# A change to a kernel

A Trainium2 kernel in raw Bass. Each change is traced through the code before it is run; then its result is given, and at the end why.

## The inputs

From the reference program:

~~~python
D_MODEL = 1024
BATCH = 1
SEQ = 256
DEPTH = 2
MLA_HEADS = 8
MLA_Q_LORA = 512
MLA_KV_LORA = 256
MLA_NOPE = 128
MLA_ROPE = 64
MLA_V = 128
ROPE_THETA = 10000.0
DIFF_HEADS = 8
DIFF_HEAD_DIM = 64
D_FF_DENSE = 2816
N_EXPERTS = 8
TOP_K = 2
D_FF_EXPERT = 3584
Q_BLOCK = 128
EPS = 1e-6
N_DENSE = (DEPTH + 1) // 2
N_MOE = DEPTH // 2
W_CQ = MLA_Q_LORA
W_CKV = MLA_KV_LORA
W_KR = MLA_ROPE
W_DQ = DIFF_HEADS * 2 * DIFF_HEAD_DIM
W_DK = DIFF_HEADS * 2 * DIFF_HEAD_DIM
W_DV = DIFF_HEADS * 2 * DIFF_HEAD_DIM
D_IN = W_CQ + W_CKV + W_KR + W_DQ + W_DK + W_DV
MLA_OUT = MLA_HEADS * MLA_V
DIFF_OUT = DIFF_HEADS * 2 * DIFF_HEAD_DIM
kernel_name = "hybrid_mla_diffattn_gated_moe_encoder"
~~~

The reference program's inputs, by name, type and shape:

~~~text
x: float32 [1, 256, 1024]
positions: int32 [1, 256]
attn_norm_g: float32 [2, 1024]
w_in: float32 [2, 1024, 3904]
w_gate: float32 [2, 1024, 2048]
mla_q_norm_g: float32 [2, 512]
mla_kv_norm_g: float32 [2, 256]
mla_w_uq: float32 [2, 512, 1536]
mla_w_ukv: float32 [2, 256, 2048]
mla_qn_nope_g: float32 [2, 128]
mla_qn_rope_g: float32 [2, 64]
mla_kn_nope_g: float32 [2, 128]
mla_kn_rope_g: float32 [2, 64]
diff_qn_g: float32 [2, 64]
diff_kn_g: float32 [2, 64]
diff_lam_q1: float32 [2, 64]
diff_lam_k1: float32 [2, 64]
diff_lam_q2: float32 [2, 64]
diff_lam_k2: float32 [2, 64]
diff_subln_g: float32 [2, 128]
w_branch_a: float32 [2, 1024, 1024]
w_branch_b: float32 [2, 1024, 1024]
w_out: float32 [2, 1024, 1024]
ffn_norm_g: float32 [2, 1024]
dense_w_gate: float32 [1, 1024, 2816]
dense_w_up: float32 [1, 1024, 2816]
dense_w_down: float32 [1, 2816, 1024]
moe_w_router: float32 [1, 1024, 8]
moe_w_gate: float32 [1, 8, 1024, 3584]
moe_w_up: float32 [1, 8, 1024, 3584]
moe_w_down: float32 [1, 8, 3584, 1024]
~~~

## The kernel

This version passes the check below. Parts that the changes do not touch are left out, as marked.

~~~python
from contextlib import ExitStack
import numpy as np
import concourse.bass as bass
from concourse import mybir
F32 = mybir.dt.float32
F32R = mybir.dt.float32r
BF16 = mybir.dt.bfloat16
U32 = mybir.dt.uint32
I32 = mybir.dt.int32
ALU = mybir.AluOpType
ACT = mybir.ActivationFunctionType
AX = mybir.AxisListType
P = 128
T = 256
TT = T // P
D = 1024
DB = D // P
DEPTH = 2
# ... lines 19 to 22 left out
EPS = 1e-6
MLA_SCALE = float((128 + 64) ** -0.5)
DIFF_SCALE = float(64 ** -0.5)
EXPERTS = 8
EXP_CHUNKS = 3584 // 512
CAP = P
# ... lines 29 to 34 left out
def columns(*parts):
    at, n = {}, 0
    for name, width in parts:
        at[name] = (n, n + width)
# ... lines 39 to 45 stand in the diff
                          ("kn0", 8), ("kn1", 8), ("qn1", 8), ("dq1", 16), ("dk1", 16), ("ob", 16))
GROUP = dict(kv=256, kr=64, cq=512, dq0=64, dk0=64, qr=64, qn0=128, kn0=128, kn1=128, qn1=128, dq1=64, dk1=64, ob=128)
# ... lines 48 to 59 left out
PIECE = 2048
KV_WIDTH = KLB * P + ROPE
RAW, HIGH = 6, 4
# ... lines 63 to 70 left out
CHUNKS = ("kv", "cq", "dq0", "dk0", "qr", "qn0", "kn0", "kn1", "qn1", "dq1", "dk1")
# ... lines 72 to 77 left out
BANKS = ("proj0", "proj1", "proj2", "score0", "score1", "trans0", "trans1", "ctx")
def bank_table():
    jobs, used = {}, {b: 0 for b in BANKS}
    def put(l, bank, *names):
        for name in names:
            jobs[l, name] = (bank, used[bank])
            used[bank] += 1
    def turns(l, which):
        put(l, "trans0", which + "0")
        put(l, "score0", which + "1")
        put(l, "trans0", which + "2")
        put(l, "score1", which + "3")
    for l in range(DEPTH):
# ... lines 91 to 113 left out
        turned = ["KV", "cqa", "cqb", "KR", "dq0a", "dq0b", "dk0a", "dk0b", "qn0a", "qn0b", "qra", "qrb", "kn0a",
                  "kn0b", "kn1a", "kn1b"]
        for u in range(2 * HEADS):
            turned += [f"W{u}"] + {1: ["qn1a", "qn1b"], 3: ["dq1a", "dq1b"], 8: ["dk1a", "dk1b"]}.get(u, [])
        turned += ["ob0", "ob1", "ob2", "ob3", "m0", "m1", "m2", "m3"]
        for n, name in enumerate(turned):
# ... lines 120 to 127 stand in the diff
                    for t in range(TT):
                        put(l, f"proj{n % 3}", f"ff{m}{c}.{t}")
                        n += 1
                put(l, "trans0", *(f"h{c}.{j}" for j in range(2 if c < FF_CHUNKS - 1 else 1)))
            put(l, "score0", "acc0.0")
            put(l, "score1", "acc0.1")
# ... lines 134 to 140 stand in the diff
JOBS, MOE_START = bank_table()
GRAN = 2048
GRANS = EXPERTS * EXP_CHUNKS * 6
PER_EXPERT = EXP_CHUNKS * 6
WS, HS = 14, 6
EARLY = 3
def along(k, rnd, per_rnd, e=0, per_e=0):
    v = k
    for reg, per in ((rnd, per_rnd), (e, per_e)):
        v = v + reg * per if isinstance(reg, int) else reg * per + v
    return v
def first_round(rnd):
    return isinstance(rnd, int) and rnd == 0
def gran(k, rnd, e=0):
    return along(k, rnd, GRANS, e, PER_EXPERT)
def step_no(c, rnd, e=0):
    return along(c, rnd, EXPERTS * EXP_CHUNKS, e, EXP_CHUNKS)
def step_use(name, s, rnd, e=0):
    return step_no(MOE_START.get(name, 0) + s, rnd, e)
# ... lines 160 to 165 stand in the diff
    per_rnd, per_e = MOE_USES[bank]
    return along(MOE_START[bank] + k, rnd, per_rnd, e, per_e)
SBUF_AT = 16512
def build(nc, x_rows, pos_row, pos_col, const, gains, lam_vecs, w_pre, ffn_row, w_router, w_exp, out, h_rows, y_rows):
    with ExitStack() as ctx:
        def sem(name):
            return ctx.enter_context(nc.semaphore(name))
        def place(name, shape, at, dt=F32):
            return nc.alloc_sbuf_tensor_at(name, [P] + shape, dt, offset=at)
        top = [SBUF_AT]
        def keep(name, shape, dt=F32):
            t = place(name, shape, top[0], dt)
            n = 4
            for s in shape:
                n *= s
            top[0] += -(-n // 32) * 32
            return t
        cst = keep("cst", [CONST_COLS])
        gn = keep("gn", [DEPTH, GAIN_COLS])
# ... lines 185 to 187 left out
        eps = keep("eps", [1])
        mx, nmx, sums, rcp = (keep(n, [12]) for n in ("mx", "nmx", "sums", "rcp"))
# ... lines 190 to 195 stand in the diff
        cnt = keep("cnt", [EXPERTS + 8])
        nrnd = keep("nrnd", [1], I32)
        slots_of = keep("slots_of", [TT, EXPERTS + 2])
        wt = keep("wt", [TT, EXPERTS + 2])
        wr = keep("wr", [DB * EXPERTS])
# ... lines 201 to 203 left out
        selb = keep("selb", [TT * EXPERTS], BF16)
        x_tok = keep("x_tok", [TT, D])
        raw_at = [top[0] + n * 4 * PIECE for n in range(RAW)]
        raw = [keep(f"raw{n}", [PIECE]) for n in range(RAW)]
        low = [place(f"raw{n}_r", [PIECE], raw_at[n], F32R) for n in range(RAW)]
        high = [keep(f"hi{n}", [PIECE], F32R) for n in range(HIGH)]
        base = top[0]
        K = 1024
# ... lines 212 to 252 left out
        hT32 = place("hT32", [DB, T], base + 68 * K)
        grow = place("grow", [D], base + 32 * K)
        y_sent = place("y_sent", [D], base + 32 * K)
        y_hi = place("y_hi", [D], base + 32 * K, F32R)
        he_hi, he_lo = (place(n, [DB, CAP], base + at * K, F32R) for n, at in (("he_hi", 84), ("he_lo", 88)))
        hidT_hi, hidT_lo = (place(n, [4, CAP], base + at * K, F32R) for n, at in (("hidT_hi", 92), ("hidT_lo", 94)))
# ... lines 259 to 264 stand in the diff
        herow = place("herow", [D], base + 104 * K)
        y_lo = place("y_lo", [D], base + 108 * K, F32R)
        zeros = place("zeros", [D], base + 108 * K)
        junk_r = place("junk_r", [D], base + 84 * K, BF16)
        ps = {b: ctx.enter_context(nc.psum_tensor(f"ps_{b}", [P, 2 * T], F32)) for b in BANKS}
        full = {b: sem(f"{b}_full") for b in BANKS}
        free = {b: sem(f"{b}_free") for b in BANKS}
# ... lines 272 to 284 left out
        row_in = sem("row_in")
# ... lines 286 to 290 left out
        x_ready = sem("x_ready")
        xs_ready = sem("xs_ready")
        rsx_ready = sem("rsx_ready")
# ... lines 294 to 306 left out
        value = sem("value")
# ... lines 308 to 326 left out
        ff_hid = sem("ff_hid")
        ff_hi_ready = sem("ff_hi_ready")
# ... lines 329 to 334 stand in the diff
        route_exp_out = sem("route_exp_out")
        sel_ready = sem("sel_ready")
        rounds_ready = sem("rounds_ready")
        gather_ready = sem("gather_ready")
# ... lines 339 to 348 left out
        rows_gained = sem("rows_gained")
# ... lines 350 to 355 left out
        he_hi_ready = sem("he_hi_ready")
        he_ready = sem("he_ready")
# ... lines 358 to 362 left out
        def c_(name):
            a, b = CONST[name]
            return cst[:, a:b]
        def g_(l, name, j=0):
            a = GAIN[name][0] + j
            return gn[:, l, a:a + 1]
        def blk(ap, b, n=P):
            return ap[:, b * n:(b + 1) * n]
# ... lines 371 to 374 left out
        def zbuf_before(l, name):
# ... lines 376 to 378 left out
            before = CHUNKS[i % len(CHUNKS)]
            return JOBS[i // len(CHUNKS), "KR" if before == "kv" else before + "b"]
        def table(which, k, t, n, half=slice(0, ROPE)):
            ap = tabs[:, which, k, t, half]
            return ap.unsqueeze(1).broadcast_to((P, n, ap.shape[-1]))
        def groups(ap, g):
            return ap.rearrange("p (n g) -> p n g", g=g)
        def h_count(l, which, blocks):
            return (2 * l + which) * DB + blocks
        def x_count(l, which):
            return {(0, 0): 0, (0, 1): 4, (1, 0): 8, (1, 1): 12}[l, which]
# ... lines 390 to 447 left out
        def _(pe):
# ... lines 449 to 457 left out
            def take(bank, n):
                pe.wait_ge(free[bank], n + 1)
                return ps[bank]
            def open_(l, name):
                return take(*JOBS[l, name])
            def mm(o, lhsT, rhs, k, n):
                m = nc.tensor.matmul(o, lhsT, rhs, start=(k == 0), stop=(k == n - 1))
                if k < n - 1:
                    pay(m)
                return m
# ... lines 468 to 472 left out
            def product(l, job, g, t, x, k0, nk, w, c0=0, pitch=None, first=False, last=False, ends=False):
# ... lines 474 to 476 left out
                for j in range(nk):
                    c = j * (pitch or w) + c0
                    cols = slice(t * P, (t + 1) * P)
# ... lines 480 to 491 left out
            def turn(l, job, srcs):
                bank, n = JOBS[l, job]
                o = take(bank, n)
                for b, src in enumerate(srcs):
                    m = nc.tensor.transpose(o[:, b * P:(b + 1) * P], src, c_("ident"))
                    if b < len(srcs) - 1:
                        pay(m)
                m.then_inc(full[bank], 1)
            def warm(l, job, n):
                bank, k = JOBS[l, job]
                o = take(bank, k)
                for i in range(n):
                    m = nc.tensor.transpose(o[:, 0:P], c_("ident"), c_("ident"))
                    if i == n - 2:
                        m.then_inc(full[bank], 1)
                m.then_inc(free[bank], 1)
            def blocks_of(rows, blocks):
                return [rows[:, t, k * P:(k + 1) * P] for k in blocks for t in range(TT)]
            def turn_x(l, name, j):
                if l == 0 and name == "x":
                    pe.wait_ge(x_in[min(j, 2)], 16)
                elif j < 2:
                    pe.wait_ge(x_ready, x_count(l, 0 if name == "x" else 1) - 2)
# ... lines 515 to 520 stand in the diff
                elif z == "kr":
                    pe.wait_ge(rotated_k, l + 1)
# ... lines 523 to 527 left out
            def attention(l):
# ... lines 529 to 666 left out
                for u in range(1, last + 1):
# ... lines 668 to 675 left out
                    turned = {2: "qn1", 4: "dq1", 9: "dk1"}.get(u)
# ... lines 677 to 720 left out
                turn(l, "m3", blocks_of(merged, (6, 7)))
                out_(0, 1, 1)
# ... lines 723 to 731 stand in the diff
                    g = DENSE_AT + DENSE.index((m, c, part))
                    if t == 0:
# ... lines 734 to 783 left out
                down(c - 1, 1, (1,), (0, 1))
                turn_x(l + 1, "x", 0)
# ... lines 786 to 807 stand in the diff
                mm(o[:, 0:E], ranks[:, 0], selb[:, 0:E], 0, 1)
# ... lines 809 to 822 stand in the diff
                pe.wait_ge(herow_in, number)
                for half, bank in enumerate(("ctx", "trans1")):
                    o = take(bank, bank_value(bank))
# ... lines 826 to 828 left out
                    m.then_inc(full[bank], 1)
            def slot_columns(ready, value):
                pe.wait_ge(weights_ready, ready)
# ... lines 832 to 834 left out
                m.then_inc(full["proj2"], 1)
            def scatter_matrix(value):
# ... lines 837 to 839 left out
                m.then_inc(full["proj2"], 1)
            def combine(t, half, bank, value):
# ... lines 842 to 844 left out
                m.then_inc(full[bank], 1)
            def experts(rnd):
# ... lines 847 to 852 left out
                def granule(k, e):
                    pe.wait_ge(gran_lo, gran(k + 1, rnd, e))
# ... lines 855 to 866 stand in the diff
                            m.then_inc(gran_done, 1)
                    m.then_inc(full[f"proj{m_}"], 1)
# ... lines 869 to 871 left out
                def turn(s, e):
                    pe.wait_ge(hid_ready, step_use("hid", s + 1, rnd, e))
                    o = take("trans0", step_use("trans0", s, rnd, e))
                    for f in range(4):
                        m = nc.tensor.transpose(o[:, f * CAP:(f + 1) * CAP], hid_e[:, f * P:(f + 1) * P], c_("ident"))
                        if owed and f < 3:
                            m.then_inc(owed.pop(0), 1)
                    m.then_inc(full["trans0"], 1)
                def down(s, k0, e):
# ... lines 881 to 886 left out
                    for half in range(2):
# ... lines 888 to 890 left out
                        order = [(k, b) for k in range(2) for b in range(2)]
                        if half and c == EXP_CHUNKS - 1:
                            order = [(k, b) for b in range(2) for k in range(2)]
                        for k, b in order:
# ... lines 895 to 898 left out
                            if c == EXP_CHUNKS - 1 and f == 3:
                                m.then_inc(full[f"score{b}"], 1)
# ... lines 901 to 913 left out
                    if s:
                        down(s - 1, first_gran(s) + 4, e)
# ... lines 916 to 922 stand in the diff
                step(0, 0)
                if first_round(rnd):
# ... lines 925 to 936 left out
                pe.wait_ge(scatter_ready, along(1, rnd, 1))
# ... lines 938 to 956 left out
        def _(act):
            def fresh(bank, n):
                act.wait_ge(full[bank], n + 1)
                return ps[bank]
            def of(l, name):
                return fresh(*JOBS[l, name])
            def gave(l, name):
                act.drain().then_inc(free[JOBS[l, name][0]], 1)
            A = nc.scalar.activation
            exp_ln = "natural_log_exp_and_others"
# ... lines 967 to 1062 left out
            def attention(l):
# ... lines 1064 to 1223 left out
                def turned_merged(j):
                    o = of(l, f"m{j}")
                    A(two(mgT_hi, j), o[:], ACT.Copy).then_inc(mg_hi_ready, 1)
# ... lines 1227 to 1231 left out
                hi(at + 35)
                for n in range(36, 40):
# ... lines 1234 to 1239 stand in the diff
                turned_merged(3)
                if l == DEPTH - 1:
# ... lines 1242 to 1245 left out
                if l == DEPTH - 1:
                    for k in range(EARLY):
                        act.wait_ge(hi_used, PRE - HIGH + k + 1)
                        act.wait_ge(gran_full[k], 16)
                        A(w_hi[k][:], w_raw[k], ACT.Copy).then_inc(gran_hi, 1)
            def dense(l):
# ... lines 1252 to 1268 left out
                for c in range(FF_CHUNKS - 1):
# ... lines 1270 to 1278 left out
                    if c == 0:
                        act.wait_ge(rsx_ready, 2 * l + 2)
# ... lines 1281 to 1290 left out
                step("u", c, 0)
                step("d", c - 1, 0)
# ... lines 1293 to 1311 stand in the diff
                    A(he_hi[:, half * 4:half * 4 + 4].rearrange("p a b -> p (a b)"), o[:], ACT.Copy)\
                        .then_inc(he_hi_ready, 1)
            def scatter_matrix(value):
                o = fresh("proj2", value)
                A(S[:], o[:, 0:T], ACT.Copy).then_inc(scatter_ready, 1)
                act.drain().then_inc(free["proj2"], 1)
            def experts(rnd):
                def high(k, e):
                    n = k % WS
                    act.wait_ge(gran_full[n], along((k // WS + 1) * 16, rnd, GRANS // WS * 16, e, PER_EXPERT // WS * 16))
                    if k >= HS or not first_round(rnd):
                        act.wait_ge(gran_done, gran(k + 1 - HS, rnd, e))
                    A(w_hi[k % HS][:], w_raw[n], ACT.Copy).then_inc(gran_hi, 1)
# ... lines 1325 to 1329 left out
                def turned(s, e):
                    o = fresh("trans0", step_use("trans0", s, rnd, e))
                    x_h = hidT_end[0] if isinstance(e, int) and e and s == EXP_CHUNKS - 1 else hidT_hi
                    A(x_h[:].rearrange("p a b -> p (a b)"), o[:], ACT.Copy).then_inc(hidT_hi_ready, 1)
                def outputs(e):
                    act.wait_ge(y_stored, along(16, rnd, 16 * STORED, e, 16))
                    y = y_hi if isinstance(e, int) else y_sent
                    for b in range(2):
                        o = fresh(f"score{b}", bank_use(f"score{b}", 0, rnd, e))
                        A(y[:, b * 512:(b + 1) * 512], o[:], ACT.Identity, scale=w_now[:, 0:1]).then_inc(y_hi_ready, 1)
                        if not isinstance(e, int):
                            act.drain().then_inc(free[f"score{b}"], 1)
                def step(s, e, more_steps=True):
                    down0, next0 = first_gran(s) + 4, first_gran(s + 1)
                    if s:
                        high(down0, e)
                    if s == EXP_CHUNKS + 1:
# ... lines 1347 to 1353 stand in the diff
                        turned(s - 1, e)
                    high(next0 + 1, e) if more_steps else high(next0, e)
                    if not more_steps:
                        high(next0 + 1, e)
                        return
                    high(next0 + 2, e)
# ... lines 1360 to 1370 stand in the diff
                    for t in range(TT):
                        A(htok[:, t], htok[:, t], ACT.Identity, scale=rsx[:, 2 * DEPTH - 1, t:t + 1])\
# ... lines 1373 to 1386 left out
            nc.scalar.dma_start(x_tok[:, :, 0:256], rows[:, :, 0:256]).then_inc(x_in[0], 16)
            nc.scalar.dma_start(gn[:], gains).then_inc(gains_in, 16)
            nc.scalar.dma_start(x_tok[:, :, 256:512], rows[:, :, 256:512]).then_inc(x_in[1], 16)
            act.preload_act_table_set(exp_ln)
            act.wait_ge(gains_in, 16)
            for l in range(DEPTH):
                attention(l)
# ... lines 1394 to 1404 stand in the diff
            with act.If(n > 1):
                with act.Fori(1, n) as rnd:
                    experts(rnd)
        @block.vector
        def _(dve):
            V = nc.vector
            def fresh(bank, n):
                dve.wait_ge(full[bank], n + 1)
                return ps[bank]
            def of(l, name):
                return fresh(*JOBS[l, name])
            def gave(l, name):
                dve.drain().then_inc(free[JOBS[l, name][0]], 1)
# ... lines 1418 to 1528 left out
                V.tensor_copy(pair[:, :, 1], c_("row_no"))
# ... lines 1530 to 1566 left out
            def attention(l):
# ... lines 1568 to 1721 left out
                def merge_b(c):
                    for t in range(TT):
                        o = of(l, f"b{c}.{t}")
                        cols = slice(c * 512, (c + 1) * 512)
# ... lines 1726 to 1763 left out
                    return
                first_low(0)
# ... lines 1766 to 1771 stand in the diff
                V.tensor_tensor(w_low[k], w_raw[k], w_hi[k][:].bitcast(F32), ALU.subtract).then_inc(gran_lo, 1)
            def add_rows(l, name, c):
                for t in range(TT):
                    add_row(l, name, c, t)
            def add_row(l, name, c, t):
                o = of(l, f"{name}{c}.{t}")
                x = x_tok[:, t, c * 512:(c + 1) * 512]
                V.tensor_tensor(x, x, o[:], ALU.add).then_inc(x_ready, 1)
                gave(l, f"{name}{c}.{t}")
            def dense(l):
# ... lines 1782 to 1825 left out
                add_rows(l, "acc", 0)
                turned_x(l + 1, "x", 0)
# ... lines 1828 to 1887 stand in the diff
                dve.wait_ge(route_exp_out, 1)
                then(lambda: V.tensor_scalar(sc1[:, 5], sc1[:, 4], 1.0, None, ALU.add),
                     lambda: V.reciprocal(sc1[:, 6], sc1[:, 5]),
                     lambda: V.tensor_tensor(sc1[:, 7], sc1[:, 6], sc1[:, 4], ALU.mult))
                for t in range(TT):
                    V.tensor_scalar(w8[:, t], oh1[:, t], sc1[:, 6, t:t + 1], None, ALU.mult)
                dve.drain()
                for t in range(TT):
                    V.scalar_tensor_tensor(w8[:, t], oh2[:, t], sc1[:, 7, t:t + 1], w8[:, t], ALU.mult, ALU.add)
                dve.drain()
            def count_rounds(l):
                E = EXPERTS
# ... lines 1900 to 1909 left out
                V.tensor_copy(nrnd[:], cnt[:, E + 1:E + 2]).then_inc(rounds_ready, 1)
                dve.drain()
            def one_hot(e):
                for t in range(TT):
                    m = V.tensor_scalar(G[:, t], c_("slot_no"), slots_of[:, t, bass.ds(e, 1)], None, ALU.is_equal)
                m.then_inc(gather_ready, 1)
            def one_weight(e):
# ... lines 1917 to 1928 stand in the diff
                dve.drain()
                for t in range(TT):
                    m = V.tensor_tensor(pair[:, t, 0:1], wt[:, t, 0:1], sc1[:, 0, t:t + 1], ALU.mult)
                m.then_inc(weights_ready, 1)
            def slot_columns(value):
# ... lines 1934 to 1936 left out
                dve.drain().then_inc(free["proj2"], 1)
# ... lines 1938 to 1940 left out
            def low_outputs(number):
                for b in range(2):
                    dve.wait_ge(y_hi_ready, number(b + 1))
                    half = slice(b * 512, (b + 1) * 512)
                    m = V.scalar_tensor_tensor(y_lo[:, half], ps[f"score{b}"][:], w_now[:, 0:1],
# ... lines 1946 to 1953 stand in the diff
                                        ps[bank][:], h.bitcast(F32), ALU.subtract)
                    m.then_inc(he_ready, 1)
                    dve.drain().then_inc(free[bank], 1)
# ... lines 1957 to 1962 left out
                        V.tensor_tensor(rt[:, 5, t], onehot[:, t], c_("first_wins"), ALU.mult)
# ... lines 1964 to 1988 left out
            def experts(rnd):
                def low(k, e):
                    dve.wait_ge(gran_hi, gran(k + 1, rnd, e))
                    V.tensor_tensor(w_low[k % WS], w_raw[k % WS], w_hi[k % HS][:].bitcast(F32), ALU.subtract)\
                        .then_inc(gran_lo, 1)
                def turned(s, e):
                    dve.wait_ge(hidT_hi_ready, step_no(s + 1, rnd, e))
                    x_h, x_l = hidT_end if isinstance(e, int) and e and s == EXP_CHUNKS - 1 else (hidT_hi, hidT_lo)
                    V.tensor_tensor(x_l[:].rearrange("p a b -> p (a b)"), ps["trans0"][:],
                                    x_h[:].rearrange("p a b -> p (a b)").bitcast(F32), ALU.subtract)\
                        .then_inc(hid_turned, 1)
                    dve.drain().then_inc(free["trans0"], 1)
# ... lines 2001 to 2005 left out
                def step(s, e, more_steps=True):
# ... lines 2007 to 2029 left out
                    if more_steps:
                        low(next0 + 3, e)
# ... lines 2032 to 2056 stand in the diff
                    weights_on()
                    dve.wait_ge(rows_stored, 16)
                step(1, 0)
# ... lines 2060 to 2076 left out
                place8 = slots_of[:, :, 0:EXPERTS]
# ... lines 2078 to 2096 left out
        def _(pool):
            G_ = nc.gpsimd
            def tables(l):
                a, _ = CONST["rope_g"]
# ... lines 2101 to 2126 left out
            for l in range(DEPTH):
# ... lines 2128 to 2134 left out
                pool.wait_ge(full[bank], n + 1)
                for t in range(TT):
# ... lines 2137 to 2144 left out
                    G_.tensor_tensor(d, r, table(0, 0, t, HEADS), ALU.mult)
                    pool.drain()
# ... lines 2147 to 2156 stand in the diff
            G_.tensor_scalar(sq_, sq_, -0.5, 1.5, ALU.mult, ALU.add)
            pool.drain()
            G_.tensor_tensor(y, y, sq_, ALU.mult)
            pool.drain().then_inc(rsx_ready, 1)
            def gather_rows(rnd, e):
                pool.wait_ge(idx_ready, along(1, rnd, EXPERTS, e, 1))
                pool.wait_ge(he_ready, along(0, rnd, 2 * EXPERTS, e, 2))
                G_.indirect_dma_start(herow[:], None, h_rows, bass.IndirectOffsetOnAxis(ap=idx[:, 0:1], axis=0))\
                    .then_inc(herow_in, 16)
            def store_rows(rnd, e):
                pool.wait_ge(y_hi_ready, along(2 * e + 2, rnd, 2 * EXPERTS))
                pool.dma_start(y_rows[e * CAP:(e + 1) * CAP, :], y_sent[:]).then_inc(y_stored, 16)
            def fetch_back(rnd):
                pool.wait_ge(back_ready, along(1, rnd, 1))
                pool.wait_ge(he_ready, along(2 * EXPERTS, rnd, 2 * EXPERTS))
                pool.wait_ge(y_stored, along(16 + 16 * STORED, rnd, 16 * STORED))
# ... lines 2173 to 2190 left out
            with pool.If(n > 1):
                with pool.Fori(1, n) as rnd:
                    pool.wait_ge(back_added, along(0, rnd, 2 * TT))
# ... lines 2194 to 2198 left out
def constants(f):
    c = np.zeros((P, CONST_COLS), np.float32)
    def put(name, a):
        c[:, CONST[name][0]:CONST[name][1]] = a
    p = np.arange(P)
    put("ident", np.eye(P))
    put("ones", 1.0)
# ... lines 2206 to 2211 stand in the diff
    put("slope", -(2.0 ** -(np.arange(1, HEADS + 1))) * (1 / DIFF_SCALE))
    put("rope_g", np.stack([f["mla_qn_rope_g"], f["mla_kn_rope_g"]], axis=1).reshape(1, -1))
    return c
def layout(a):
# ... lines 2216 to 2219 left out
    def cols(v):
        return v.reshape(L, -1, P).transpose(2, 0, 1)
    def twice(v):
        return cols(np.concatenate([v, v], axis=1))
# ... lines 2224 to 2228 left out
    def put(g, w):
        w = w.reshape(P, -1)
        w_pre[g, :, 0:w.shape[1]] = w
# ... lines 2232 to 2261 left out
    E, C = EXPERTS, EXP_CHUNKS
# ... lines 2263 to 2286 left out
~~~

## The check

Each version is built for the chip and then run in the instruction-level simulator with its race detector on. The run must end, and the outputs must be finite and agree with the reference within bounds. A version can fail by a data race, a semaphore race, a deadlock, NaN or inf, wrong values, a read of memory that it has not written, or a refusal by the build. The simulator fills memory that was never written with NaN and refuses most reads of bytes that still belong to an earlier tile. The race detector takes semaphore waits and drains, with what follows from them, as order. Queue order serves between TensorE's matmuls and transposes, except in the row-tile case below; on another engine it does not order a compute instruction's write after an earlier compute instruction's read, whatever the distance. It also counts as data races, when nothing orders them, two engines on one PSUM bank and 32-partition quadrant, reads included; two matmuls from different row tiles of one tiling mode into one bank and quadrant; and two Pool instructions in which different Q7 cores both read or both write the same 16 partitions, the cores being counted from each operand's start partition. A wait on an engine's compute instruction covers its earlier compute instructions. Most reads of SBUF or PSUM bytes last written under another tensor's name are refused, padding included.

## Change 1, to the kernel above

~~~diff
--- before.py
+++ after.py
@@ -39,7 +39,8 @@
         n += width
     return at, n
 CONST, CONST_COLS = columns(("ident", P), ("slope", HEADS), ("inv_freq", HALF), ("rope_g", DEPTH * 2 * ROPE),
-                            ("before", P), ("ones", P), ("slot_no", CAP), ("first_wins", EXPERTS), ("row_no", TT))
+                            ("before", P), ("ones", P), ("slot_no", CAP), ("first_wins", EXPERTS), ("row_no", TT),
+                            ("earlier", EXPERTS * EXPERTS))
 GAIN, GAIN_COLS = columns(("attn", DB), ("ffn", DB), ("q_lat", QLB), ("kv_lat", KLB), ("qn", 1), ("kn", 1),
                           ("dq", 1), ("dk", 1), ("sub", 1))
 STAT, STAT_COLS = columns(("kv", TT), ("kr", TT), ("cq", TT), ("dq0", 16), ("dk0", 16), ("qr", 16), ("qn0", 8),
@@ -120,8 +121,8 @@
             put(l, f"trans{n % 2}", name)
         put(l, "score0", "o0.0")
         put(l, "score1", "o0.1")
-        turns(l, "f")
         if l % 2 == 0:
+            turns(l, "f")
             n = 0
             for c in range(FF_CHUNKS):
                 for m in "gu":
@@ -134,7 +135,10 @@
             put(l, "trans1", "acc1.0")
             put(l, "ctx", "acc1.1")
         else:
-            put(l, "trans1", "logit")
+            put(l, "trans0", "f0", "f3")
+            put(l, "score0", "f1", "first2")
+            put(l, "score1", "f2", "first3")
+            put(l, "proj0", "logit")
             put(l, "proj1", "warm")
             put(l, "proj2", "rank")
     return jobs, used
@@ -160,6 +164,8 @@
 def first_gran(s):
     return 6 * s - 2 if s else 0
 MOE_USES = dict(ctx=(10, 1), trans1=(10, 1), proj2=(9, 1), score0=(8, 1), score1=(8, 1))
+FIRST_ROWS = (("ctx", MOE_START["ctx"]), ("trans1", MOE_START["trans1"]), JOBS[DEPTH - 1, "first2"],
+              JOBS[DEPTH - 1, "first3"])
 STORED = EXPERTS - 1
 ZERO_ROW = STORED * CAP
 def bank_use(bank, k, rnd, e=0):
@@ -190,6 +196,7 @@
         ss, ms, ry, rq = (keep(n, [STAT_COLS]) for n in ("ss", "ms", "ry", "rq"))
         ssx, msx, epsx, rsx, rqx = (keep(n, [2 * DEPTH, TT]) for n in ("ssx", "msx", "epsx", "rsx", "rqx"))
         rt = keep("rt", [6, TT, EXPERTS])
+        lgs = keep("lgs", [TT, EXPERTS])
         sc1 = keep("sc1", [8, TT])
         back = keep("back", [5, 2, TT])
         back_at = keep("back_at", [2, TT], U32)
@@ -259,6 +266,8 @@
         hidT_end = [place(n, [4, CAP], base + at * K, F32R) for n, at in (("hidT_end_hi", 84), ("hidT_end_lo", 86))]
         silu_e, hid_e = place("silu_e", [4 * P], base + 96 * K), place("hid_e", [4 * P], base + 98 * K)
         G = place("G", [TT, CAP], base + 100 * K)
+        ahead = place("ahead", [TT * EXPERTS, 2 * EXPERTS], base + 96 * K)
+        ties = place("ties", [TT * EXPERTS, EXPERTS], base + 97 * K)
         S = place("S", [T], base + 102 * K, F32R)
         htok = place("htok", [TT, D], base + 104 * K)
         ranks = place("ranks", [2, P], base + 76 * K, BF16)
@@ -329,6 +338,9 @@
         ff_ready = sem("ff_ready")
         router_act = sem("router_act")
         router_dve = sem("router_dve")
+        router_gained = sem("router_gained")
+        first_he_hi = sem("first_he_hi")
+        first_he = sem("first_he")
         silu_ready = sem("silu_ready")
         hid_ready = sem("hid_ready")
         route_exp_in = sem("route_exp_in")
@@ -515,6 +527,23 @@
                 else:
                     pe.wait_ge(x_ready, x_count(l, 0 if name == "x" else 1))
                 turn(l, f"{name}{j}", blocks_of(x_tok, (2 * j, 2 * j + 1)))
+            def turn_rows_of(l, j):
+                t, half = j // 2, j % 2
+                pe.wait_ge(x_ready, x_count(l, 1) - TT * 2 + TT * half + t + 1)
+                turn(l, f"f{j}", [x_tok[:, t, k * P:(k + 1) * P] for k in range(4 * half, 4 * half + 4)])
+            def logits(l, t, half):
+                o = ps[JOBS[l, "logit"][0]]
+                if (t, half) == (0, 0):
+                    pe.wait_ge(router_gained, 1)
+                    o = open_(l, "logit")
+                pe.wait_ge(router_act, {(0, 0): 1, (1, 0): 2, (0, 1): 3, (1, 1): 4}[t, half])
+                if (t, half) == (1, 1):
+                    pe.wait_ge(router_dve, 1)
+                for k in range(4 * half, 4 * half + 4):
+                    m = mm(o[:, t * EXPERTS:(t + 1) * EXPERTS], hT32[:, k, t * P:(t + 1) * P], blk(wr, k, EXPERTS),
+                           k + t, DB + TT - 1)
+                if (t, half) == (1, 1):
+                    m.then_inc(full[JOBS[l, "logit"][0]], 1)
             def turn_z(l, z, job, blocks):
                 if z == "qr":
                     pe.wait_ge(rotated_q, l + 1)
@@ -723,9 +752,15 @@
                 pe.wait_ge(mg_ready, l * 4 + 4)
                 out_(1, 0, 0)
                 out_(1, 0, 1)
+                if l % 2:
+                    turn_rows_of(l, 0)
                 out_(1, 1, 0)
-                turn_x(l, "f", 0)
-                turn_x(l, "f", 1)
+                if l % 2:
+                    turn_rows_of(l, 2)
+                    logits(l, 0, 0)
+                else:
+                    turn_x(l, "f", 0)
+                    turn_x(l, "f", 1)
                 out_(1, 1, 1)
             def dense(l):
                 def in_(m, c, part, t):
@@ -786,22 +821,13 @@
                 turn_x(l + 1, "x", 1)
                 down(c, 0, (1,), (0, 1))
             def route(l):
-                pe.wait_ge(row_in, 32)
-                o = open_(l, "logit")
-                for k in range(DB):
-                    if k == DB // 2:
-                        turn_x(l, "f", 2)
-                        turn_x(l, "f", 3)
-                    if k % 4 == 0:
-                        pe.wait_ge(router_act, k // 4 + 1)
-                    if k % 4 == 2:
-                        pe.wait_ge(router_dve, k // 4 + 1)
-                    for t in range(TT):
-                        m = mm(o[:, t * EXPERTS:(t + 1) * EXPERTS], hT32[:, k, t * P:(t + 1) * P], blk(wr, k, EXPERTS),
-                               k + t, DB + TT - 1)
-                m.then_inc(full["trans1"], 1)
+                turn_rows_of(l, 1)
+                logits(l, 1, 0)
+                turn_rows_of(l, 3)
+                logits(l, 0, 1)
+                logits(l, 1, 1)
                 settle()
-                warm(l, "warm", 20)
+                warm(l, "warm", 12)
                 pe.wait_ge(sel_ready, 1)
                 o = open_(l, "rank")
                 E = EXPERTS
@@ -809,14 +835,15 @@
                 mm(o[:, E:2 * E], ranks[:, 0], selb[:, E:2 * E], 0, 2)
                 mm(o[:, E:2 * E], ranks[:, 1], selb[:, 0:E], 1, 2)
                 mm(o[:, 2 * E:4 * E], ranks[:, 1], selb[:, 0:2 * E], 0, 1).then_inc(full["proj2"], 1)
-            def gather(bank_value):
-                pe.wait_ge(rows_gained, 1)
+            def gather():
                 pe.wait_ge(gather_ready, 1)
-                for half, bank in enumerate(("ctx", "trans1")):
-                    o = take(bank, bank_value(bank))
-                    for b in range(4):
+                for q, (bank, n) in enumerate(FIRST_ROWS):
+                    if q % 2 == 0:
+                        pe.wait_ge(rows_gained, q // 2 + 1)
+                    o = take(bank, n)
+                    for b in range(2):
                         for t in range(TT):
-                            c = (half * 4 + b) * P
+                            c = (q * 2 + b) * P
                             m = mm(o[:, b * CAP:(b + 1) * CAP], htok[:, t, c:c + P], G[:, t], t, TT)
                     m.then_inc(full[bank], 1)
             def turn_rows(number, bank_value):
@@ -855,12 +882,17 @@
                     return w_hi[k % HS][:], w_low[k % WS]
                 def project(m_, s, e):
                     o = take(f"proj{m_}", step_use(f"proj{m_}", s, rnd, e))
+                    quarters = first_round(rnd) and s == 0 and m_ == 0
                     for half in range(2):
-                        if m_ == 0 and s % EXP_CHUNKS == 0:
+                        if quarters:
+                            pe.wait_ge(first_he, half + 1)
+                        elif m_ == 0 and s % EXP_CHUNKS == 0:
                             pe.wait_ge(he_ready, along(2 * (s // EXP_CHUNKS) + half + 1, rnd, 2 * EXPERTS, e, 2))
                         h, lo_ = granule(first_gran(s) + 2 * m_ + half, e)
                         for k in range(4):
                             kk = half * 4 + k
+                            if quarters and k == 2:
+                                pe.wait_ge(he_ready, half + 1)
                             m = three(o[:], he_hi[:, kk], he_lo[:, kk], blk(h, k, 512), blk(lo_, k, 512),
                                       kk == 0, kk == DB - 1)
                         if half == 0:
@@ -916,7 +948,7 @@
                 def first_columns():
                     slot_columns(along(1, rnd, EXPERTS), bank_use("proj2", 0, rnd))
                 if first_round(rnd):
-                    gather(lambda bank: bank_use(bank, 0, rnd))
+                    gather()
                 else:
                     first_columns()
                     turn_rows(along(0, rnd, 16 * EXPERTS), lambda bank: bank_use(bank, 0, rnd))
@@ -1234,6 +1266,8 @@
                     hi(at + n)
                 turned_merged(0)
                 turned_merged(1)
+                if l == DEPTH - 1:
+                    act.preload_act_table_set(exp_ln)
                 if l < DEPTH - 1:
                     hi(at + 40)
                 turned_merged(2)
@@ -1293,19 +1327,43 @@
                 turned_hid(c)
                 step("d", c - 1, 1)
             def route(l):
-                for j in (0, 2):
+                n = 2 * l + 1
+                half_sum, rest = epsx[:, n, 0:1], epsx[:, n, 1:2]
+                def turned(j):
+                    t, half = j // 2, j % 2
+                    blocks = 2 if j == 3 else 4
                     o = of(l, f"f{j}")
-                    for b in range(2):
-                        k = 2 * j + b
-                        m = A(hT32[:, k], o[:, b * T:(b + 1) * T], ACT.Identity, scale=g_(l, "ffn", k))
-                    m.then_inc(router_act, 1)
-                    gave(l, f"f{j}")
-                row_squares(l, 1)
+                    A(hT32[:, 4 * half:4 * half + blocks, t * P:(t + 1) * P], groups(o[:, 0:blocks * P], P), ACT.Copy)\
+                        .then_inc(router_act, 1)
+                    if j < 3:
+                        gave(l, f"f{j}")
+                def squares_of(t, cols, dst, ready):
+                    act.wait_ge(x_ready, x_count(l, 1) - 2 * TT + ready)
+                    act.drain()
+                    A(junk_r[:, cols], x_tok[:, t, cols], ACT.Square, accum_out=dst)
+                turned(0)
+                squares_of(1, slice(0, 512), half_sum, 2)
+                act.drain()
+                A(rest, half_sum, ACT.Identity, bias=eps[:, 0:1], scale=1.0 / D)
+                turned(2)
+                squares_of(0, slice(0, D), ssx[:, n, 0:1], 3)
+                act.drain()
+                A(rsx[:, n, 0:1], ssx[:, n, 0:1], ACT.Ln, bias=eps[:, 0:1], scale=1.0 / D)
+                turned(1)
+                squares_of(1, slice(512, D), ssx[:, n, 1:2], 4)
+                turned(3)
+                act.drain()
+                A(rsx[:, n, 1:2], ssx[:, n, 1:2], ACT.Ln, bias=rest, scale=1.0 / D)
+                act.drain()
+                A(rsx[:, n], rsx[:, n], ACT.Exp, scale=-0.5).then_inc(xs_ready, 1)
                 act.wait_ge(hi_used, PRE)
                 act.wait_ge(gran_full[EARLY], 16)
                 A(w_hi[EARLY][:], w_raw[EARLY], ACT.Copy).then_inc(gran_hi, 1)
-                act.wait_ge(route_exp_in, 1)
-                A(sc1[:, 4], sc1[:, 3], ACT.Exp).then_inc(route_exp_out, 1)
+            def first_gathered():
+                for q, (bank, n) in enumerate(FIRST_ROWS):
+                    o = fresh(bank, n)
+                    A(he_hi[:, 2 * q:2 * q + 2].rearrange("p a b -> p (a b)"), o[:, 0:2 * CAP], ACT.Copy)\
+                        .then_inc(he_hi_ready if q % 2 else first_he_hi, 1)
             def gathered(bank_value):
                 for half, bank in enumerate(("ctx", "trans1")):
                     o = fresh(bank, bank_value(bank))
@@ -1347,7 +1405,7 @@
                         outputs(e)
                     if s:
                         high(down0 + 1, e)
-                    if more_steps:
+                    if more_steps and not (first_round(rnd) and s == 0):
                         high(next0, e)
                     silu_of_gate(s, e)
                     if s:
@@ -1360,11 +1418,16 @@
                     high(next0 + 3, e)
                     if s == EXP_CHUNKS - 1:
                         gathered(lambda bank: bank_use(bank, 1, rnd, e))
-                if not first_round(rnd):
+                if first_round(rnd):
+                    first_gathered()
+                    high(EARLY + 1, 0)
+                    act.wait_ge(route_exp_in, 1)
+                    A(sc1[:, 4], sc1[:, 3], ACT.Exp).then_inc(route_exp_out, 1)
+                    act.preload_act_table(ACT.Silu)
+                else:
                     for k in range(EARLY):
                         high(k, 0)
-                gathered(lambda bank: bank_use(bank, 0, rnd))
-                if not first_round(rnd):
+                    gathered(lambda bank: bank_use(bank, 0, rnd))
                     high(EARLY, 0)
                 if first_round(rnd):
                     act.wait_ge(rsx_ready, 2 * DEPTH)
@@ -1394,11 +1457,7 @@
                 if l % 2 == 0:
                     dense(l)
                 else:
-                    act.preload_act_table_set(exp_ln)
                     route(l)
-            act.preload_act_table(ACT.Silu)
-            act.wait_ge(full["trans1"], MOE_START["trans1"])
-            act.wait_ge(full["proj2"], MOE_START["proj2"])
             experts(0)
             act.wait_ge(rounds_ready, 1)
             n = act.value_load(nrnd[0:1, 0:1], min_val=1, max_val=MAX_ROUNDS)
@@ -1766,6 +1825,10 @@
                 add_row(l, "o", 0, 0)
                 first_low(1)
                 add_row(l, "o", 0, 1)
+                V.memset(slots_of[:, :, EXPERTS:], 1.0e6)
+                V.memset(wt[:, :, EXPERTS:], 0.0)
+                a, b = CONST["before"][0], CONST["ones"][1]
+                V.tensor_copy(ranks[:].rearrange("p a b -> p (a b)"), cst[:, a:b])
                 first_low(2)
             def first_low(k):
                 dve.wait_ge(gran_hi, k + 1)
@@ -1828,60 +1891,68 @@
                 turned_x(l + 1, "x", 1)
                 add_rows(l, "acc", 1)
             def route(l):
-                oh1, l2, oh2, sc = (rt[:, n] for n in range(2, 6))
-                w8, place8 = wt[:, :, 0:EXPERTS], slots_of[:, :, 0:EXPERTS]
-                sel = selb[:].rearrange("p (a b) -> p a b", a=TT)
+                oh1, oh2, order = rt[:, 2], rt[:, 4], rt[:, 5]
+                place8 = slots_of[:, :, 0:EXPERTS]
                 n = 2 * l + 1
                 E = EXPERTS
-                def turned_32(j):
-                    o = of(l, f"f{j}")
-                    for b in range(2):
-                        k = 2 * j + b
-                        m = V.tensor_scalar(hT32[:, k], o[:, b * T:(b + 1) * T], g_(l, "ffn", k), None, ALU.mult)
-                    m.then_inc(router_dve, 1)
-                    gave(l, f"f{j}")
-                def gained(half):
+                def gained(t, half):
                     cols = slice(half * 512, (half + 1) * 512)
-                    for t in range(TT):
-                        m = V.tensor_tensor(htok[:, t, cols], x_tok[:, t, cols], grow[:, cols], ALU.mult)
-                    return m
-                turned_32(1)
-                add_rows(l, "o", 1)
+                    return V.tensor_tensor(htok[:, t, cols], x_tok[:, t, cols], grow[:, cols], ALU.mult)
+                add_row(l, "o", 1, 0)
                 dve.wait_ge(row_in, 32)
-                gained(0)
-                V.memset(slots_of[:, :, E:], 1.0e6)
-                V.memset(wt[:, :, E:], 0.0)
-                turned_32(3)
-                gained(1).then_inc(rows_gained, 1)
-                a, b = CONST["before"][0], CONST["ones"][1]
-                V.tensor_copy(ranks[:].rearrange("p a b -> p (a b)"), cst[:, a:b])
+                gained(0, 0)
+                add_row(l, "o", 1, 1)
+                gained(1, 0).then_inc(rows_gained, 1)
+                o = of(l, "f3")
+                V.tensor_copy(hT32[:, 6:8, P:2 * P], groups(o[:, 2 * P:4 * P], P)).then_inc(router_dve, 1)
+                gave(l, "f3")
+                gained(0, 1)
                 o = of(l, "logit")
-                lg = o[:, 0:TT * E].rearrange("p (a b) -> p a b", a=TT)
-                def best(src, m_, f_, onehot):
-                    V.tensor_reduce(sc1[:, m_], src, AX.X, ALU.max)
-                    dve.drain()
-                    for t in range(TT):
-                        V.scalar_tensor_tensor(sc[:, t], src[:, t], sc1[:, m_, t:t + 1], c_("first_wins"),
-                                               ALU.is_equal, ALU.mult)
-                    dve.drain()
-                    V.tensor_reduce(sc1[:, f_], sc, AX.X, ALU.max)
-                    dve.drain()
-                    for t in range(TT):
-                        V.tensor_scalar(onehot[:, t], c_("first_wins"), sc1[:, f_, t:t + 1], None, ALU.is_equal)
-                    dve.drain()
-                best(lg, 0, 1, oh1)
-                V.scalar_tensor_tensor(l2, oh1, -3.0e38, lg, ALU.mult, ALU.add)
-                dve.drain().then_inc(free["trans1"], 1)
-                best(l2, 2, 1, oh2)
-                V.tensor_tensor(sel, oh1, oh2, ALU.add).then_inc(sel_ready, 1)
+                V.tensor_copy(lgs[:].rearrange("p a b -> p (a b)"), o[:, 0:TT * E])
+                gave(l, "logit")
+                lg = lgs[:]
+                other, own = lg.unsqueeze(2).broadcast_to((P, TT, E, E)), lg.unsqueeze(3).broadcast_to((P, TT, E, E))
+                four = ahead[:].rearrange("p (t e) (k f) -> p t e k f", t=TT, k=2)
+                tie = ties[:].rearrange("p (t e) f -> p t e f", t=TT)
+                V.tensor_tensor(four[:, :, :, 0], other, own, ALU.is_gt)
+                V.tensor_tensor(tie, other, own, ALU.is_equal)
+                dve.drain()
+                for t in range(TT):
+                    V.tensor_tensor(four[:, t, :, 1], tie[:, t],
+                                    c_("earlier").rearrange("p (e f) -> p e f", e=E), ALU.mult)
+                dve.drain()
+                V.tensor_reduce(order.rearrange("p a b -> p (a b)"), ahead[:], AX.X, ALU.add)
+                dve.drain()
+                V.tensor_scalar(selb[:], order.rearrange("p a b -> p (a b)"), 2.0, None, ALU.is_lt)\
+                    .then_inc(sel_ready, 1)
+                dve.wait_ge(rsx_ready, n + 1)
+                for t in range(TT):
+                    V.tensor_scalar(sc1[:, 1, t:t + 1], order[:, t, 0:1], 2.0, rsx[:, n, t:t + 1], ALU.is_lt, ALU.mult)
+                dve.drain()
+                o = of(l, "rank")
+                for t in range(TT):
+                    m = V.tensor_scalar(G[:, t], c_("slot_no"), o[:, t * E:t * E + 1], sc1[:, 1, t:t + 1],
+                                        ALU.is_equal, ALU.mult)
+                m.then_inc(gather_ready, 1)
+                gained(1, 1).then_inc(rows_gained, 1)
+                V.tensor_scalar(oh1, order, 0.0, None, ALU.is_equal)
+                V.tensor_scalar(oh2, order, 1.0, None, ALU.is_equal)
+            def margin(l):
+                oh1, l2 = rt[:, 2], rt[:, 3]
+                V.tensor_reduce(sc1[:, 0], lgs[:], AX.X, ALU.max)
+                V.scalar_tensor_tensor(l2, oh1, -3.0e38, lgs[:], ALU.mult, ALU.add)
+                dve.drain()
+                V.tensor_reduce(sc1[:, 2], l2, AX.X, ALU.max)
+                dve.drain()
                 V.tensor_tensor(sc1[:, 3], sc1[:, 2], sc1[:, 0], ALU.subtract)
                 dve.drain()
-                dve.wait_ge(rsx_ready, n + 1)
-                V.tensor_tensor(sc1[:, 3], sc1[:, 3], rsx[:, n], ALU.mult).then_inc(route_exp_in, 1)
-                V.tensor_scalar(sc, sel, -1.0e6, 1.0e6, ALU.mult, ALU.add)
-                dve.drain()
+                V.tensor_tensor(sc1[:, 3], sc1[:, 3], rsx[:, 2 * l + 1], ALU.mult).then_inc(route_exp_in, 1)
+            def slots(l):
                 o = of(l, "rank")
-                V.tensor_tensor(place8, o[:, 0:TT * E].rearrange("p (a b) -> p a b", a=TT), sc, ALU.add)
+                V.tensor_scalar(rt[:, 3], rt[:, 5], 2.0, 1.0e6, ALU.is_ge, ALU.mult)
+                dve.drain()
+                V.tensor_tensor(slots_of[:, :, 0:EXPERTS],
+                                o[:, 0:TT * EXPERTS].rearrange("p (a b) -> p a b", a=TT), rt[:, 3], ALU.add)
                 dve.drain()
             def expert_weights(l):
                 oh1, oh2, w8 = rt[:, 2], rt[:, 4], wt[:, :, 0:EXPERTS]
@@ -1917,12 +1988,6 @@
                 for t in range(TT):
                     m = V.tensor_copy(pair[:, t, 0:1], wt[:, t, bass.ds(e, 1)])
                 m.then_inc(weights_ready, 1)
-            def first_hot():
-                n = 2 * DEPTH - 1
-                for t in range(TT):
-                    m = V.tensor_scalar(G[:, t], c_("slot_no"), slots_of[:, t, 0:1], rsx[:, n, t:t + 1], ALU.is_equal,
-                                        ALU.mult)
-                m.then_inc(gather_ready, 1)
             def first_weight():
                 n = 2 * DEPTH - 1
                 V.reciprocal(sc1[:, 0], rsx[:, n])
@@ -1946,8 +2011,16 @@
                                                y_hi[:, half].bitcast(F32), ALU.mult, ALU.subtract)
                     m.then_inc(y_ready, 1)
                     dve.drain().then_inc(free[f"score{b}"], 1)
-            def gathered(value, halves=(0, 1)):
-                for half, bank in zip(halves, (("ctx", "trans1")[h] for h in halves)):
+            def first_gathered():
+                for q, (bank, _) in enumerate(FIRST_ROWS):
+                    dve.wait_ge(he_hi_ready if q % 2 else first_he_hi, q // 2 + 1)
+                    h = he_hi[:, 2 * q:2 * q + 2].rearrange("p a b -> p (a b)")
+                    m = V.tensor_tensor(he_lo[:, 2 * q:2 * q + 2].rearrange("p a b -> p (a b)"),
+                                        ps[bank][:, 0:2 * CAP], h.bitcast(F32), ALU.subtract)
+                    m.then_inc(he_ready if q % 2 else first_he, 1)
+                    dve.drain().then_inc(free[bank], 1)
+            def gathered(value):
+                for half, bank in enumerate(("ctx", "trans1")):
                     dve.wait_ge(he_hi_ready, value(half + 1))
                     h = he_hi[:, half * 4:half * 4 + 4].rearrange("p a b -> p (a b)")
                     m = V.tensor_tensor(he_lo[:, half * 4:half * 4 + 4].rearrange("p a b -> p (a b)"),
@@ -2032,25 +2105,21 @@
                     if s == EXP_CHUNKS - 1 and more_steps:
                         gathered(lambda n: along(2 + n, rnd, 2 * EXPERTS, e, 2))
                 if first_round(rnd):
-                    first_hot()
+                    first_gathered()
+                    margin(DEPTH - 1)
+                    slots(DEPTH - 1)
+                    low(EARLY, 0)
+                    expert_weights(DEPTH - 1)
+                    first_weight()
+                    count_rounds(DEPTH - 1)
                 else:
                     one_hot(0)
-                if not first_round(rnd):
                     one_weight(0)
                     slot_columns(bank_use("proj2", 0, rnd))
                     weights_on()
-                if not first_round(rnd):
-                    for k in range(EARLY):
+                    for k in range(EARLY + 1):
                         low(k, 0)
-                low(EARLY, 0)
-                gathered(lambda n: along(n, rnd, 2 * EXPERTS), (0,))
-                if first_round(rnd):
-                    expert_weights(DEPTH - 1)
-                gathered(lambda n: along(n, rnd, 2 * EXPERTS), (1,))
-                if first_round(rnd):
-                    first_weight()
-                if first_round(rnd):
-                    count_rounds(DEPTH - 1)
+                    gathered(lambda n: along(n, rnd, 2 * EXPERTS))
                 step(0, 0)
                 if first_round(rnd):
                     slot_columns(bank_use("proj2", 0, rnd))
@@ -2147,10 +2216,18 @@
                     m = G_.tensor_tensor(d, d, s, ALU.add)
                 m.then_inc(rotated_q, 1)
             n = 2 * DEPTH - 1
+            pool.wait_ge(row_in, 32)
+            by_block = wr[:].rearrange("p (k e) -> p k e", e=EXPERTS)
+            a, b = GAIN["ffn"]
+            G_.tensor_tensor(by_block, by_block, gn[:, DEPTH - 1, a:b].unsqueeze(2).broadcast_to((P, DB, EXPERTS)),
+                             ALU.mult).then_inc(router_gained, 1)
             pool.wait_ge(xs_ready, n + 1)
             m_, y, sq_ = msx[:, n], rsx[:, n], rqx[:, n]
-            G_.tensor_scalar(m_, ssx[:, n], 1.0 / D, EPS, ALU.mult, ALU.add)
+            G_.tensor_scalar(m_[:, 0:1], ssx[:, n, 0:1], 1.0 / D, EPS, ALU.mult, ALU.add)
+            G_.tensor_scalar(m_[:, 1:2], ssx[:, n, 1:2], 1.0 / D, None, ALU.mult)
             G_.tensor_tensor(sq_, y, y, ALU.mult)
+            pool.drain()
+            G_.tensor_tensor(m_[:, 1:2], m_[:, 1:2], epsx[:, n, 1:2], ALU.add)
             pool.drain()
             G_.tensor_tensor(sq_, sq_, m_, ALU.mult)
             pool.drain()
@@ -2206,6 +2283,8 @@
     put("before", p[:, None] < p[None, :])
     put("slot_no", np.arange(CAP)[None])
     put("row_no", p[:, None] + P * np.arange(TT))
+    e = np.arange(EXPERTS)
+    put("earlier", (e[None] < e[:, None]).reshape(1, -1))
     put("first_wins", np.arange(EXPERTS, 0, -1)[None])
     freq = np.float32(10000.0) ** (-np.arange(HALF, dtype=np.float32) / np.float32(HALF))
     put("inv_freq", freq[None])
~~~

### Trace

1. Hunks in order.
- `CONST` gains `earlier` (64 columns), filled in `constants`.
- Bank table, layer 1: f0, f3 on `trans0`; f1, first2 on `score0`; f2, first3 on `score1`; logit moves from `trans1` to `proj0`.
- `FIRST_ROWS`: ctx, trans1, score0, score1.
- New SBUF names: `lgs`, `ahead` (base+96K), `ties` (base+97K). New semaphores: `router_gained`, `first_he_hi`, `first_he`.
- PE: `turn_rows_of`, `logits`, new `route`, `warm` 12, `gather` in quarters, `project` waits per quarter.
- ACT: table preload moved, new `route`, `first_gathered`, `high(4)` moved forward, Exp moved, two `full` waits removed.
- DVE: memsets and `ranks` copy moved into attention; rank-based `route`; `margin`, `slots`, `first_gathered`; `first_hot` removed.
- Pool: `wr` scaled by the gain; the mean built in two halves.

2. `x_ready`, layer 1. `x_count(1,1)`=12, so `add_row` o0.0, o0.1, o1.0, o1.1 give 9, 10, 11, 12. `turn_rows_of` waits 8+2·half+t+1: j=0→9, j=2→10, j=1→11, j=3→12, each the row and half it transposes. `squares_of` waits 8+ready: (t1, first half) 10, (t0, whole) 11, (t1, second half) 12. These match.

3. Bank turns. PE issues f0, f2, f1, f3. `trans0` sees f0 then f3; `score0` sees o0.0, f1, first2; `score1` sees o0.1, f2, first3. Each has one release: ACT `gave` for j<3, DVE `gave(l,"f3")`, DVE `first_gathered` for the four quarters. ctx and trans1 use `MOE_START`, equal to `bank_use(bank,0,0)`. `MOE_START` of the score banks grows by first2 and first3, and `bank_use` follows it. The counts agree.

4. Bank f3 (`trans0`) now has two readers. ACT `turned(3)` copies `o[:, 0:2*P]` after `of(l,"f3")`; DVE runs `o = of(l, "f3")` and `V.tensor_copy(hT32[:, 6:8, P:2*P], groups(o[:, 2*P:4*P], P))`. Both cover 128 partitions of one 2 KiB bank ([P, 512] fp32). Does anything order the two reads?
- ACT before DVE: ACT's copy increments `router_act` (to 4). The printed waits on it are all on PE. DVE waits before its copy: `full` of o1.0 and o1.1, `row_in`, `full["trans0"]` for f3. All of these are raised by PE or DMA at or before the f3 transposes, and ACT's copy starts only after those transposes. None can cover it.
- DVE before ACT: DVE increments `router_dve` and `free["trans0"]`. ACT's last waits before the copy in `turned(3)` are `full` of f1, `x_ready`≥12 and `full` of f3. `x_ready`=12 comes from `add_row(l,"o",1,1)`, which precedes DVE's f3 copy. `full` of f3 precedes it too.
- `of` for both engines is printed and is a bare `wait_ge(full[bank], n+1)`.
The Trainium skill, page "PSUM — Partial Sum Buffer", states that a ScalarE read and a VectorE read on one bank and quadrant collide even on disjoint columns. Before the change each f job had one reader (ACT j=0,2; DVE j=1,3). This is a data race, unordered on every schedule.

5. Release of f3. DVE alone frees `trans0`, without ACT's read. The next PE write to `trans0` is `turn(s,e)` in the experts. Before it, `logits(1,1)` waits `router_act`≥4, so PE is ordered after ACT's read. This suspicion closes on that wait.

6. Logit accumulation. Issue order is (0,0), (1,0), (0,1), (1,1); `router_act` counts ACT's order 0, 2, 1, 3, giving 1, 2, 3, 4 as in the dictionary. `start` needs k+t=0, the first matmul only; `stop` needs k+t=8, so k=7, t=1, the last. Columns 8:16 find their bits cleared by the first start and overwrite. The f1 and f3 transposes go to other banks. Only the last matmul skips `pay`, so its increment is free. `hT32[:,6:8,128:256]` is covered by `router_dve`≥1, and `wr` by `router_gained`. Whether `proj0` was released by its last attention user lies in lines left out.

7. Norm statistics. `half_sum` is written by `accum_out`, drained, and `rest` = half/D + eps. Then Ln(ssx1/D + rest) gives the full mean. Pool forms `m_[:,1:2]` = ssx1/D + `epsx[:,n,1:2]`, with drains between the dependent steps. `xs_ready` comes from the last Exp, which covers the earlier ACT writes. Pool waits n+1=4; the earlier three increments are in lines left out. `junk_r` writes are separated by `act.drain()`. Pool reads `gn` in the new multiply; no wait of Pool on `gains_in` is printed.

8. Ranking. `ahead` is 16×16×4 = 1024 bytes at 96K and `ties` is 512 bytes at 97K, so they do not overlap. Both halves of `ahead` are written before the drained reduce. `order` counts larger logits plus equal earlier ones; `earlier[e,f]` = f<e. `order`<2 selects the top two. `lgs` is written, then `gave` drains. `silu_e` later reuses 96K: ACT writes it after gate matmuls that wait on `first_he`, which follows these DVE reads. `G` takes one PSUM pointer scalar and one SBUF pointer scalar, both fp32; the Trainium skill's VectorE page demands only that the dtypes match, and the builder's own rule is not printed.

9. DVE neighbours. `oh1` is written at the end of `route` and read in `margin`; `first_gathered` drains in between. `margin` drains between `l2`, its max and the subtract. `slots` overwrites `rt[:,3]` after those drains. In `first_gathered`, DVE reads each bank only after ACT's `first_he_hi` or `he_hi_ready`, so the two engines are ordered there, unlike step 4. `he_hi` at 84K overlays `junk_r`, whose last write is drained on ACT.

10. Quarter waits. `first_round(rnd) and s == 0 and m_ == 0`: half 0 waits `first_he`≥1 (blocks 0, 1) and `he_ready`≥1 (blocks 2, 3); half 1 waits 2 and 2. `he_ready` still gets two increments for expert 0. `rows_gained` reaches 1 after both first halves and 2 after `gained(1,1)`, matching q=0 and q=2.

11. Deadlock search. ACT `high(4)` waits `gran_full` only, since 4<HS. ACT then waits `route_exp_in` from `margin`, which follows DVE's `first_gathered`, fed by ACT's earlier copies. DVE `low(3)` needs `gran_hi`≥4, given in ACT's `route`. `rsx_ready`≥4 needs `xs_ready`, which needs `full` of f3, not any later DVE step. PE's f3 needs f0 released by ACT, done first. The printed waits form no cycle.

12. Weighing. The certain fault is step 4: ACT and DVE both read bank `trans0` during job f3 with no wait between them, and the detector counts reads by two engines on one bank and quadrant. It is met in layer 1's routing, before the ranking code. A build refusal of the new four-dimensional broadcasts or the PSUM pointer scalar is possible but not shown by printed lines. The forecast is a data race.

Verdict before the run: it fails with a data race (chance of passing: 6 in 100).

### Result

The version failed with a data race.

~~~text
PsumBankConflict: PSUM bank conflict (core 0): Activation READ(ps_trans0) and the earlier DVE READ(ps_trans0) both use PSUM bank 5, partitions 0-31, and nothing orders them: the earlier instruction is DVE instruction #779 and engine Activation is only synchronized with DVE instructions through #777.
Prior Instruction I-12103 : DVE TensorCopy wait:S[trans0_full]>=65 out=[dt.float32@hT32_173_set+1664:[[2048, 128], [256, 2], [1, 128]]] in=[dt.float32@ps_trans0_set+256:[[512, 128], [1, 256]]]  update:S[router_dve]++1
Current Instruction I-9344 : ACT Activation wait:S[trans0_full]>=65 out=[dt.float32@hT32_173_set+1152:[[2048, 128], [256, 2], [1, 128]]] in=[dt.float32@ps_trans0_set:[[512, 128], [1, 256]], 0, 1, 0] func=ActivationFunctionType.Copy  update:S[router_act]++1
~~~

## Trying a fix

Step 4 found this: the "earlier DVE READ" is its f3 copy of columns 256 up, "Activation READ" is `turned(3)`; both wait only for `trans0_full` 65. This repair orders the pair. ACT's copy already raises `router_act` to 4, so a DVE wait suffices.

~~~diff
--- before.py
+++ after.py
@@ -1905,4 +1905,5 @@
                 gained(1, 0).then_inc(rows_gained, 1)
                 o = of(l, "f3")
+                dve.wait_ge(router_act, 4)
                 V.tensor_copy(hT32[:, 6:8, P:2 * P], groups(o[:, 2 * P:4 * P], P)).then_inc(router_dve, 1)
                 gave(l, "f3")
~~~

The DVE read of `trans0` now follows ACT's, and DVE's release of f3 covers both. No cycle arises: before `turned(3)` ACT needs `x_ready` 12, which DVE raises earlier, and f3's transposes. No count changes, and 4 is the last `router_act` value. The remaining risk is a second fault hidden behind this one, in the early `ranks` copy, the moved granule or the four-dimensional compares; the printed lines show none. Chance of passing: 77 in 100.

The patched version passed the check.

The pass confirms that ordering DVE's f3 copy after ACT's closes the fault, and that no second one lay behind it in the check; the patched version was not run on a chip. The wait cures the fault: it adds the one missing order. It gives up the overlap of the two f3 copies and holds DVE's following work too. Letting `turned(3)` copy all four blocks, with `router_dve` and the release adapted, would be another place.

## Why change 1 failed

The deciding rule is on the Trainium skill's page "PSUM — Partial Sum Buffer": a ScalarE read and a VectorE read collide on one bank and quadrant even at disjoint columns. That page measures status 1004 and mostly wrong data for colliding readers, so on a chip the two copies can collide and return wrong data when they overlap (not run). Before the change, the sole reader of each f job of layer 1 needed no such order.

The trace in hindsight. The forecast of a data race was right. Step 4 decided it and holds: it named the pair of reads and the missing order. Steps 6 and 7 rested on left-out lines (release of `proj0`, the earlier `xs_ready` increments), step 8 on an unprinted builder rule. The build accepted the broadcasts and the PSUM pointer scalar, which settles step 12's doubt of a refusal. Step 5's release by DVE alone was closed on `router_act` ≥ 4 on PE; in the patched version DVE itself waits for that count, so its release covers ACT's read too.

To carry over. When the evacuation of one PSUM job is split between ScalarE and VectorE for overlap, check whether both halves lie in the same bank and quadrant and, if they do, whether something orders the two reads: a shared wait on the `full` semaphore does not order the two readers, and disjoint columns do not help.
